# A change to a kernel

A Trainium2 kernel in raw Bass. Each change is traced through the code before it is run; then its result is given, and at the end why.

## The inputs

From the reference program:

~~~python
D_MODEL = 1024
BATCH = 1
SEQ = 512
DEPTH = 2
GRID_W = 64
CTX_LEN = 256
N_MIXERS = 2
N_SSD_LAYERS = (DEPTH + N_MIXERS - 1) // N_MIXERS
N_ATTN_LAYERS = DEPTH // N_MIXERS
EPS = 1e-6
SSD_EXPAND = 2
D_INNER = SSD_EXPAND * D_MODEL
SSD_HEADDIM = 64
SSD_HEADS = D_INNER // SSD_HEADDIM
SSD_GROUPS = 8
SSD_HPG = SSD_HEADS // SSD_GROUPS
D_STATE = 128
CONV_W = 5
SSD_CHUNK = 128
CONV_DIM = D_INNER + 2 * SSD_GROUPS * D_STATE
SSD_IN_DIM = 2 * D_INNER + 2 * SSD_GROUPS * D_STATE + 2 * SSD_HEADS
HEAD_DIM = 64
N_Q_HEADS = D_MODEL // HEAD_DIM
N_KV_HEADS = 4
Q_PER_KV = N_Q_HEADS // N_KV_HEADS
D_ATTN = N_Q_HEADS * HEAD_DIM
QKV_DIM = (N_Q_HEADS + 2 * N_KV_HEADS) * HEAD_DIM
ROPE_AXIS_DIM = HEAD_DIM // 2
ROPE_THETA = 10000.0
Q_BLOCK = 128
N_EXPERTS = 16
D_EXPERT = D_MODEL
EC_CAPACITY = 2
DEPTH_2 = 1
CHUNK = 64
N_MEM = 256
BRANCH_WIDTH = 512
N_BRANCH = 3
LRU_WIDTH = BRANCH_WIDTH
LRU_BLOCKS = 8
LRU_BLOCK = LRU_WIDTH // LRU_BLOCKS
CONV_WIDTH = 4
LRU_C = 8.0
def setup_inputs(seed=0):
    out = dict(first_inputs(seed))
    for name, value in second_inputs(seed + 1).items():
        if name != "x":
            out[name + "_2"] = value
    return out
def setup_inputs(seed=0):
    import zlib
    import numpy as np
    out = dict(_drawn_inputs(seed))
    spreads = {}
    factors = {'attn_q_norm_w': 8.0,
     'attn_k_norm_w': 8.0,
     'lru_b_a_2': 22.642,
     'lru_b_x_2': 8.0,
     'pool_scale_2': 4.909,
     'b_gate_2': 8.0,
     'g_mix_post_2': 3.454,
     'g_mem_pre_2': 4.44,
     'g_mem_kv_2': 2.959,
     'g_mem_post_2': 13.894,
     'g_ffn_pre_2': 11.422,
     'g_ffn_post_2': 22.021}
    for name, (base, spread) in spreads.items():
        noise = np.random.default_rng([zlib.crc32(name.encode()), seed]).standard_normal(out[name].shape)
        drawn = base * np.exp(spread * noise) if base else spread * noise
        out[name] = __import__('jax').numpy.asarray(drawn.astype(out[name].dtype))
    for name, factor in factors.items():
        out[name] = (out[name] * factor).astype(out[name].dtype)
    return out
~~~

## The kernel

This version passes the check below. Parts that the changes do not touch are left out, as marked.

~~~python
import itertools
from contextlib import ExitStack
import numpy as np
import concourse.bass as bass
from concourse import mybir
F32 = mybir.dt.float32
F32R = mybir.dt.float32r
BF16 = mybir.dt.bfloat16
ALU = mybir.AluOpType
ACT = mybir.ActivationFunctionType
AX = mybir.AxisListType
P = 128
D = 1024
KD = D // P
LAT, CTX = 512, 256
NL, NC = LAT // P, CTX // P
# ... lines 17 to 20 left out
DI = 2048
H = 32
# ... lines 23 to 30 left out
E = 16
# ... lines 32 to 39 left out
AREA = 34848
# ... lines 41 to 66 left out
        first, before = len(self.ends), self.marks
# ... lines 68 to 72 left out
        before, blocks_before, out = self.marks, self.blocks_p, []
# ... lines 74 to 86 left out
        k, ks, cols, _ = blocks[m]
# ... lines 88 to 96 left out
        k, ks, cols, _ = blocks[m]
# ... lines 98 to 154 left out
class Stage:
    def __init__(self, env, base):
        self.env = env
        self.at = base
    def __enter__(self):
        self.es = ExitStack()
        self.bank = self.env.sem_banks[self.env.stage % 2]
# ... lines 162 to 165 left out
    def sb(self, name, shape):
        size = int(np.prod(shape[1:]))
        self.at += size
        assert self.at <= AREA, (name, self.at)
        return carve(self.env, self.at - size, shape)
# ... lines 171 to 174 left out
    def sem(self, name):
        num = self.bank[self.n]
        self.n += 1
        return self.es.enter_context(self.env.nc.semaphore(f"{name}_{self.env.stage}", num))
# ... lines 179 to 196 left out
def carve_r(env, name, at, shape, dtype=F32R):
# ... lines 198 to 213 left out
def setup(env):
    nc, ins = env.nc, env.ins
    with Stage(env, 0) as st:
# ... lines 217 to 233 left out
        ps = env.ps
# ... lines 235 to 241 left out
        def _(pool):
            pool.memset(rows[:], 0.0).then_inc(masks, 1)
            pool.memset(env.ones[:], 1.0)
            pool.memset(env.ident[:], 0.0)
# ... lines 246 to 248 left out
            pool.affine_select(out=env.ident[:], in_=env.ident[:], compare_op=ALU.not_equal, fill=1.0,
# ... lines 250 to 257 left out
            pool.tensor_copy(env.ident_b[:], env.ident[:])
# ... lines 259 to 266 left out
        def _(pe):
            pe.wait_ge(masks, 2)
            pe.wait_ge(loaded, 16 * (len(pieces) + 1))
            for t in range(tiles):
                pe.transpose(ps[:, t, 0:P], rows[:, t, :], env.ident[:]).then_inc(turned, 1)
# ... lines 272 to 287 left out
def col(env, name, i=0):
    a = env.col_at[name] + i
    return env.cols[:, a:a + 1]
class Modulate:
    def __init__(self, env, st, chunks, banks, keep=()):
        self.env, self.chunks, self.banks, self.keep = env, chunks, banks, keep
# ... lines 294 to 311 left out
    def prepare(self, pool):
        pool.memset(self.cond, 0.0)
        pool.tensor_copy(self.pick, self.env.ident[:, 0:2])
        pool.drain()
        pool.tensor_copy(self.cond[:, :, 0:2], self.env.cond[:])
        for j in range(1, 4):
            pool.tensor_tensor(self.pick, self.pick, self.env.ident[:, 32 * j:32 * j + 2], ALU.add)
            pool.drain()
        pool.drain().then_inc(self.ready, 1)
    def products(self, pe, i, k):
        env, bank = self.env, self.banks[0]
# ... lines 323 to 328 left out
        for q in range(KD):
            j = 32 * (q % 4)
            mm = pe.matmul(env.ps[j:j + 32, bank, :], self.cond[:, q, :], w[:, q, :], start=q < 4, stop=q >= 4,
                           skip_group_check=True)
# ... lines 333 to 338 left out
    def sums(self, pe, i):
# ... lines 340 to 349 left out
    def turn(self, pe, i):
        pe.wait_ge(self.added, i + 1)
        for j in range(4):
            a = i * HALF + j * P
            tr = pe.transpose(self.env.ps[:, self.banks[1], 2 * j:2 * j + 2], self.rows[:, a:a + P], self.env.ident[0:2, 0:2])
        tr.then_inc(self.turned, 1)
    def file(self, dve, i):
        env, (layer, c) = self.env, self.chunks[i]
# ... lines 358 to 375 left out
def prologue(env, base, hT):
    ps, ring = env.ps, env.ring_
# ... lines 378 to 380 left out
    with Stage(env, base) as st:
# ... lines 382 to 384 left out
        ss, rstd = st.sb("mean_square", [P, NT]), st.sb("rstd", [P, NT])
# ... lines 386 to 401 left out
        def _(pe):
            def turn(n):
                o, m, u, k = groups[n]
                if n >= 4:
                    pe.wait_ge(out, n - 3)
                pe.wait_ge(scaled, (o + m) // P)
                for j in range(o // P, (o + m) // P):
                    a = j * P - o
                    tr = pe.transpose(ps[:, n % 4, a:a + P], x[:, j, k * P:(k + 1) * P], env.ident[:])
                tr.then_inc(turned, 1)
            for i in range(2):
                mod.products(pe, i, at[i])
                mod.sums(pe, i)
                mod.turn(pe, i)
            for n in range(4):
                turn(n)
            mod.products(pe, 2, at[2])
            for n in range(4, 6):
                turn(n)
            mod.sums(pe, 2)
            for n in range(6, 8):
                turn(n)
            mod.turn(pe, 2)
            mod.products(pe, 3, at[3])
            mod.sums(pe, 3)
            mod.turn(pe, 3)
            for n in range(8, len(groups)):
                turn(n)
        @block.scalar
        def _(act):
# ... lines 432 to 436 left out
            act.activation(rstd, ss, ACT.Sqrt).then_inc(rooted, 1)
# ... lines 438 to 440 left out
            for i in range(NT):
                act.activation(x[:, i, :], x[:, i, :], ACT.Copy, scale=rstd[:, i:i + 1]).then_inc(scaled, 1)
# ... lines 443 to 453 left out
        def _(dve):
# ... lines 455 to 457 left out
            dve.reciprocal(rstd, rstd).then_inc(inverse, 1)
# ... lines 459 to 474 left out
        mm = pe.matmul(out, a, b, start=start and n == 0, stop=stop and n == 2)
    return mm
def norm_turn(env, base, src, hT, groups, width=D, token_out=None, load=None, keep=None, ssd=False, ahead=()):
    parts = isinstance(hT, tuple)
    ps, ring = env.ps, env.ring_
    nt = sum(g[1] for g in groups)
    kd = width // P
    with Stage(env, base) as st:
# ... lines 483 to 489 left out
        rstd = st.sb("rstd", [P, nt])
# ... lines 491 to 495 left out
        whole = st.sb("features", [P, 2, HALF]) if parts else None
# ... lines 497 to 531 left out
        def _(act):
            for i in range(nt + 2):
# ... lines 534 to 541 left out
                if 1 <= i <= nt:
                    act.wait_ge(eps_in, i)
                    act.activation(rstd[:, i - 1:i], ss[:, i - 1:i], ACT.Sqrt).then_inc(rooted, 1)
                if ssd and i >= 2:
                    act.wait_ge(inverse, i - 1)
                    act.activation(xn[:, i - 2, :], src[:, t0 + i - 2, :], ACT.Copy, scale=rstd[:, i - 2:i - 1]).then_inc(scaled, 1)
            n = 0
            for gi, (_, m, sc, sh) in enumerate(groups):
                for k in range(kd):
                    if parts and not sh:
# ... lines 552 to 554 left out
                    elif parts:
# ... lines 556 to 567 left out
        def _(dve):
            for i in range(nt + 2):
# ... lines 570 to 579 left out
                if i >= 2:
                    dve.wait_ge(rooted, i - 1)
                    dve.reciprocal(rstd[:, i - 2:i - 1], rstd[:, i - 2:i - 1]).then_inc(inverse, 1)
                    if not ssd:
                        dve.drain()
                        dve.tensor_scalar(xn[:, i - 2, :], src[:, t0 + i - 2, :], rstd[:, i - 2:i - 1], None, ALU.mult).then_inc(scaled, 1)
            n = 0
            for gi, (_, m, sc, sh) in enumerate(groups):
                for k in range(kd):
                    if parts:
# ... lines 590 to 610 left out
        def _(pe):
            n = 0
            for first, m, _, _ in groups:
                pe.wait_ge(scaled, first - t0 + m)
                for k in range(kd):
# ... lines 616 to 619 left out
                    for j in range(m):
                        tr = pe.transpose(ps[:, n % 8, j * P:(j + 1) * P], xn[:, first - t0 + j, k * P:(k + 1) * P],
                                          env.ident[:])
# ... lines 623 to 640 left out
def ssd_project(env, t, base):
    ps, ring, ins = env.ps, env.ring_, env.ins
    nz, nx = DI // HALF, (DI + 2 * G * NS) // HALF
    ft = nx * 4
    with Stage(env, base) as st:
        tm = st.sb("token_major", [P, 2, TOK])
        zb = st.sb("silu_z", [P, 2, HALF])
        pad = st.sb("padded", [P, 2, PADW])
# ... lines 649 to 666 left out
        parts = [[(all_k, slice(0, 2 * H), 2)]] + [marked(HALF)] * nz + [[(all_k, slice(f * P, (f + 1) * P), 2) for f in range(4)]] * nx
        m0, b0, blocks = ring.marks, ring.blocks_p, []
        for n, chunk in enumerate(parts):
# ... lines 670 to 709 left out
        def _(pe):
# ... lines 711 to 717 left out
            for n in range(nz):
                for b in range(4):
# ... lines 720 to 722 left out
                    for i in range(NT):
# ... lines 724 to 726 left out
                        elif b == 0 and i == 4:
                            pe.wait_ge(out, 2)
                            for j in range(NT):
                                tr = pe.transpose(ps[:, 5, j * 2 * H:(j + 1) * 2 * H], sx[0:2 * H, 0, j * P:(j + 1) * P],
                                                  env.ident[0:2 * H, 0:2 * H])
# ... lines 732 to 743 left out
                    elif b == 2:
                        mod.sums(pe, n)
                    elif b == 3:
                        mod.turn(pe, n)
            g = g0
            def turn(f):
                pe.wait_ge(silu, f + 1)
                if f >= 1:
                    pe.wait_ge(filed, f)
                b = 4
                src = sx[:, f % 2, :]
                for i in range(NT):
                    tr = pe.transpose(ps[:, b + i // 4, (i % 4) * P:(i % 4 + 1) * P], src[:, i * P:(i + 1) * P], env.ident[:])
                tr.then_inc(turned, 1)
            for f in range(ft):
# ... lines 759 to 771 left out
                if 1 <= f <= 24:
                    turn(f - 1)
                n = nz + f // 4
                if n < mod.n:
                    if f % 4 == 1:
                        mod.products(pe, n, at[n])
                    elif f % 4 == 2:
                        mod.sums(pe, n)
                    elif f % 4 == 3:
                        mod.turn(pe, n)
# ... lines 782 to 872 left out
def ssd_scan(env, t, base):
    ps = env.ps
# ... lines 875 to 893 left out
    with Stage(env, base) as st:
# ... lines 895 to 905 left out
        ex = env.parts[:, 0, 0:6 * W4].rearrange("p (b d w) -> p b d w", b=3, d=2)
# ... lines 907 to 915 left out
        sums, sums_e, sums_v = st.sem("sums"), st.sem("sums_exp"), st.sem("sums_neg")
# ... lines 917 to 946 left out
        def _(pe):
            af = flat(t.a[:])
            for b, lhs in enumerate((env.tri[:, 0, :], env.tri[:, 1, :], env.tri[:, 2, :], env.tri[:, 3, :], env.ones[:])):
                mm = pe.matmul(ps[:, b, 0:NT * 2 * H], lhs, af, start=True, stop=True)
            mm.then_inc(sums, 1)
# ... lines 952 to 959 left out
            def front(u):
# ... lines 961 to 963 left out
                for d in range(2):
                    if 2 * u + d >= 3:
                        pe.wait_ge(exp_s, 2 * u + d - 2)
                    pe.matmul(spread_at(u, d), env.ident_b[:], env.mask_b[:, d:d + 1, :].broadcast_to([P, HPG, P]),
                              start=True, stop=False, skip_group_check=True)
                    k = d * G + g
                    pe.matmul(spread_at(u, d), sel[:, k:k + 1].broadcast_to([P, P]), acB[:, c, :], start=False, stop=True,
                              skip_group_check=True).then_inc(bc_s, 1)
# ... lines 972 to 1012 left out
        def _(act):
            act.activation(lndt, t.dt[:], ACT.Ln)
            act.wait_ge(sums, 1)
# ... lines 1016 to 1102 left out
        def _(dve):
            dve.tensor_reduce(blocks_, env.ident[:].rearrange("p (j h) -> p h j", h=HPG), AX.X, ALU.add)
            dve.tensor_reduce(picks, env.ident[:, 0:2 * H].rearrange("p (g h) -> p g h", h=HPG), AX.X, ALU.add)
            dve.drain()
            dve.tensor_reduce(y1[:, 0:2 * G], env.ident[:, 2 * H:P].rearrange("p (g h) -> p g h", h=HPG), AX.X, ALU.add)
# ... lines 1108 to 1159 left out
def project_add(env, base, X, hT, kd, gate=None, norm=None, load=None, out=None, ahead=None):
    ps, ring = env.ps, env.ring_
    nk = -(-kd // KD)
    with Stage(env, base) as st:
        spread = st.sb("row_weights", [P, D])
# ... lines 1165 to 1181 left out
        def _(sp):
            sp.dma_start(spread, (norm if gate is None else gate).partition_broadcast(P)).then_inc(row_in, 16)
# ... lines 1184 to 1206 left out
        def _(act):
# ... lines 1208 to 1215 left out
            if gate is None:
                act.activation(junk[:, 0:1], env.ones[:, 0:1], ACT.Sqrt)
# ... lines 1218 to 1231 left out
        def _(dve):
# ... lines 1233 to 1235 left out
            if gate is not None:
                for n in range(2):
                    h = slice(n * HALF, (n + 1) * HALF)
                    for j in range(NL):
                        dve.wait_ge(ring.done, closed(n, j))
                        dve.tensor_tensor(o[:, j % 2, h], ps[:, 4 * n + j, :], spread[:, h], ALU.mult)
# ... lines 1242 to 1247 left out
            def weigh(n, j):
                h = slice(n * HALF, (n + 1) * HALF)
                dve.wait_ge(squared, n * NL + j + 1)
                dve.tensor_tensor(o[:, j, h], ps[:, 4 * n + j, :], spread[:, h], ALU.mult)
# ... lines 1252 to 1264 left out
def gate_turn(env, base, y, rstd, parts):
    ps, ring = env.ps, env.ring_
    order = list(reversed(range(NT)))
    with Stage(env, base) as st:
# ... lines 1269 to 1274 left out
        bank = lambda p, b: ps[:, 4 * (p % 2) + b, :]
# ... lines 1276 to 1283 left out
        def _(dve):
            def lows(p):
                for b in range(4):
                    dve.wait_ge(high, 4 * p + b + 1)
                    hi, lo = (quad(x, b) for x in parts[order[p]])
                    dve.tensor_tensor(lo, bank(p, b), hi, ALU.subtract).then_inc(low, 1)
# ... lines 1290 to 1296 left out
            dve.tensor_scalar(rstd, rstd, EPS, None, ALU.add).then_inc(eps_in, 1)
            dve.wait_ge(rooted, 1)
            dve.reciprocal(rstd, rstd)
        @block.scalar
        def _(act):
            for p, i in enumerate(order):
                act.wait_ge(gated, p + 1)
                act.drain()
                act.activation(zb[:, p % 2, :], y[:, i, :], ACT.Square, scale=float(DI) ** -0.5,
                               accum_out=rstd[:, i:i + 1]).then_inc(squared, 1)
                for b in range(4):
                    act.wait_ge(turned, 4 * p + b + 1)
                    act.activation(quad(parts[i][0], b), bank(p, b), ACT.Copy).then_inc(high, 1)
            act.wait_ge(eps_in, 1)
            act.activation(rstd, rstd, ACT.Sqrt).then_inc(rooted, 1)
        @block.tensor
        def _(pe):
            for p, i in enumerate(order):
                pe.wait_ge(gated, p + 1)
                for b in range(4):
                    if p >= 2:
                        pe.wait_ge(low, 4 * (p - 2) + b + 1)
                    for k in range(4):
                        a = (4 * b + k) * P
                        tr = pe.transpose(bank(p, b)[:, k * P:(k + 1) * P], y[:, i, a:a + P], env.ident[:])
                    tr.then_inc(turned, 1)
def ssd_out(env, base, X, rstd, parts, gates, load):
    ps, ring = env.ps, env.ring_
    kd, pairs = 2 * KD, KD
    per = pairs - 1 + NT
    with Stage(env, base) as st:
# ... lines 1328 to 1345 left out
        def _(pe):
            for m, (_, ks, cols, _) in enumerate(cuts):
# ... lines 1348 to 1350 left out
                for i in range(NT):
                    if n == 1 and q == 0:
                        pe.wait_ge(out, i + 1)
                    for k in (2 * q, 2 * q + 1):
                        mm = products(pe, ps[:, i, :], tuple(x[:, k, :] for x in parts[i]), (hi[:, k % 2, :], lo[:, k % 2, :]),
# ... lines 1356 to 1370 left out
        def _(dve):
# ... lines 1372 to 1379 left out
            def leave(n):
                h = slice(n * HALF, (n + 1) * HALF)
                for i in range(NT):
                    dve.wait_ge(ring.done, m0 + n * per + pairs + i)
                    dve.scalar_tensor_tensor(o[:, i % 2, :], ps[:, i, :], rstd[:, i:i + 1], rows[:, int(i >= NL), h],
                                             ALU.mult, ALU.mult).then_inc(out, 1)
                    dve.drain()
                    dve.tensor_tensor(X[:, i, h], X[:, i, h], o[:, i % 2, :], ALU.add)
            for m in range(pairs + CUTS - 1):
                low(m)
            dve.wait_ge(rows_in, 16 * len(gates))
            dve.wait_ge(x_in, 16 * len(load))
            leave(0)
            for m in range(pairs + CUTS - 1, 2 * pairs):
                low(m)
            leave(1)
def dispatch(env, layer, X, nt, start, top):
    ps = env.ps
    segs = [(0, NL)] + ([(NL, NC)] if nt > NL else [])
    rows = 16 if nt == NL else 48
    rounds = PICK[0] // 8
    with Stage(env, nt * D) as st:
        xT = st.sb("features", [P, KD, nt * P])
# ... lines 1403 to 1409 stand in the diff
        mx, sm = st.sb("row_max", [P, nt]), st.sb("row_sum", [P, nt])
        aff = st.sb("affinities", [P, NL, rows])
        left = [st.sb(f"left_to_pick{i}", [rows, LAT]) for i in range(2)]
        val = st.sb("picked_values", [rows, PICK[0]])
        twice = [st.sb(f"{n}_twice", [rows, 2, m]) for m in PICK for n in ("index", "value")]
        at_u = st.sb("picked_index", [rows, PICK[0]]).bitcast(mybir.dt.uint32)
        assert st.at <= top
        w_in, squared, eps_in, rooted = st.sem("router_in"), st.sem("squared"), st.sem("eps_in"), st.sem("rooted")
        inverse, stored, kept = st.sem("rstd_ready"), st.sem("rows_stored"), st.sem("sum_kept")
        scaled = st.sem("rows_scaled")
# ... lines 1420 to 1427 stand in the diff
            sp.dma_start(env.sum_dram[layer][0:nt * P, :].rearrange("(t p) d -> p t d", p=P), X[:, 0:nt, :]).then_inc(kept, 16)
            start(sp)
            sp.wait_ge(stored, 16 * nt)
# ... lines 1431 to 1436 stand in the diff
            def turn(i):
                for h in range(2):
                    b = 2 * (i % 3) + h
                    if i >= 3:
                        pe.wait_ge((out_a, out_v)[h], i - 2)
                    for k in range(4):
# ... lines 1443 to 1466 stand in the diff
                tr = pe.transpose(ps[0:rows, 0, i * P:(i + 1) * P], aff[:, i, :], env.ident[:])
            tr.then_inc(by_expert, 1)
            pe.wait_ge(picked, 1)
            for q, x in enumerate(twice[0:2 * len(segs)]):
                tr = pe.transpose(ps[0:2 * PICK[q // 2], 1, 64 * q:64 * q + rows], x.rearrange("p n s -> p (n s)"),
                                  env.ident[0:rows, 0:rows])
            tr.then_inc(by_slot, 1)
        @block.scalar
        def _(act):
            for i in range(nt):
                act.wait_ge(turned, 2 * i + 1)
                act.activation(xT[:, 0:4, i * P:(i + 1) * P], ps[:, 2 * (i % 3), :].rearrange("p (k t) -> p k t", k=4),
                               ACT.Copy).then_inc(out_a, 1)
                act.drain()
                act.activation(junk, X[:, i, :], ACT.Square, scale=float(D) ** -0.5, accum_out=ss[:, i:i + 1]).then_inc(squared, 1)
            act.wait_ge(eps_in, 1)
            act.activation(rstd, ss, ACT.Sqrt).then_inc(rooted, 1)
            act.wait_ge(centred, 1)
            act.activation(lg, lg, ACT.Exp).then_inc(exped, 1)
            act.wait_ge(turned, 2 * nt)
            act.wait_ge(kept, 16)
            for i in range(nt):
                act.activation(X[:, i, :], X[:, i, :], ACT.Copy, scale=rstd[:, i:i + 1]).then_inc(scaled, 1)
                act.wait_ge(scaled, i + 1)
                act.dma_start(env.xn_dram[layer][i * P:(i + 1) * P, :], X[:, i, :]).then_inc(stored, 16)
        @block.vector
        def _(dve):
            def out(i):
                dve.wait_ge(turned, 2 * i + 2)
                dve.tensor_copy(xT[:, 4:8, i * P:(i + 1) * P],
# ... lines 1497 to 1509 stand in the diff
            n = len(segs)
            dve.tensor_copy(shift[:, 0:n, :], ps[:, 7, 0:n * E].rearrange("p (u e) -> p u e", e=E))
            dve.wait_ge(rooted, 1)
            dve.reciprocal(rstd, rstd).then_inc(inverse, 1)
# ... lines 1514 to 1520 stand in the diff
            dve.drain()
            dve.tensor_reduce(mx, lg, AX.X, ALU.max)
            dve.drain()
            dve.tensor_tensor(lg, lg, spread(mx), ALU.subtract).then_inc(centred, 1)
            dve.wait_ge(exped, 1)
            dve.tensor_reduce(sm, lg, AX.X, ALU.add)
            dve.drain()
            dve.reciprocal(mx, sm)
            dve.drain()
            dve.wait_ge(cleared, 1)
            for u, (o, m) in enumerate(segs):
                last = dve.tensor_tensor(aff[:, 0:m, 32 * u:32 * u + E], lg[:, o:o + m, :],
                                         mx[:, o:o + m].unsqueeze(2).broadcast_to([P, m, E]), ALU.mult)
            dve.drain().then_inc(aff_s, 1)
            dve.wait_ge(by_expert, 1)
            a, b = left
            dve.tensor_copy(a, ps[0:rows, 0, :])
            dve.drain()
            for r in range(rounds):
                s = slice(8 * r, 8 * r + 8)
                dve.max(val[:, s], a)
# ... lines 1542 to 1548 left out
            for q, x in enumerate(twice[0:2 * len(segs)]):
# ... lines 1550 to 1554 left out
            dve.tensor_copy(env.picks[0:m, :], ps[0:m, 1, 0:E])
            if nt > NL:
                dve.tensor_scalar(env.picks[m:PICKS, :], ps[0:r, 1, 160:160 + E], float(LAT), None, ALU.add)
            for n in range(2):
                dve.tensor_scalar(env.spots[n * m:(n + 1) * m, :], ps[n * m:(n + 1) * m, 1, 0:E], 2.0, float(n), ALU.mult, ALU.add)
            dve.tensor_copy(env.gates[:], ps[:, 1, 64:64 + E])
            if nt > NL:
                for n in range(2):
                    dve.tensor_scalar(env.spots_c[n * r:(n + 1) * r, :], ps[n * r:(n + 1) * r, 1, 160:160 + E], 2.0,
                                      float(2 * LAT + n), ALU.mult, ALU.add)
                dve.tensor_copy(env.gates_c[:], ps[0:2 * r, 1, 224:224 + E])
def experts_columns(env, layer, X, nt, stream):
    ps, ring = env.ps, env.ring_
    L, R = PICK
    ctx = nt > NL
    segs = [(0, L)] + ([(L, R)] if ctx else [])
    S = sum(m for _, m in segs)
    with Stage(env, 0) as st:
# ... lines 1573 to 1584 left out
        g0, a0, a1 = layer * 16 * (E // 2), layer * 32 * E, 32 if ctx else 16
# ... lines 1586 to 1600 left out
        def _(sp):
# ... lines 1602 to 1606 left out
            stream.load_to(sp, CHUNKS * E)
            for n in range(CHUNKS * E - len(stream.slots), CHUNKS * E):
# ... lines 1609 to 1612 left out
            sp.wait_ge(added, a0 + a1 * E)
# ... lines 1614 to 1617 left out
        def _(pool):
# ... lines 1619 to 1627 left out
            for e in range(E):
# ... lines 1629 to 1637 left out
                if e + 2 < E:
                    gather(e + 2)
        @block.tensor
        def _(pe):
            def groups(bank, n, xs, ws, first, last):
                for i, (x, w) in enumerate(zip(xs, ws)):
                    mm = pe.matmul(ps[i * n:(i + 1) * n, bank, :], x, w, start=first, stop=last, skip_group_check=True)
                return mm
            def turn_gathered(e):
                pe.wait_ge(gathered[e % 2], g0 + 16 * (e // 2 + 1))
                for k in range(KD):
                    tr = pe.transpose(ps[:, T + k // 4, k % 4 * S:(k % 4 + 1) * S], rows_in[e % 2][:, k * P:(k + 1) * P],
                                      env.ident[0:S, 0:S])
# ... lines 1651 to 1678 left out
            for e in range(E):
# ... lines 1680 to 1686 left out
                if e + 1 < E:
                    turn_gathered(e + 1)
                if ctx:
                    pe.wait_ge(hc_s, e + 1)
                    for j in range(4):
                        tr = pe.transpose(ps[:, C, j * 2 * R:(j + 1) * 2 * R], sc[:, j * P:(j + 1) * P], env.ident[0:2 * R, 0:2 * R])
                    tr.then_inc(tc_s, 1)
                pe.wait_ge(h_s, e + 1)
                for j in range(4):
                    tr = pe.transpose(ps[:, G, j * P:(j + 1) * P], h[:, j * P:(j + 1) * P], env.ident[:])
# ... lines 1697 to 1717 left out
        def _(act):
            def gathered_out(e):
                act.wait_ge(turned, e + 1)
                for k in range(KD):
                    for u, (o, m) in enumerate(segs):
# ... lines 1723 to 1728 left out
            for e in range(E):
# ... lines 1730 to 1737 left out
                if e + 1 < E:
# ... lines 1739 to 1743 left out
        def _(dve):
            dve.wait_ge(g2_in, a1 * 2)
            for e in range(E):
# ... lines 1747 to 1764 left out
def expert_stream(env, layer):
    area = [carve(env, AREA - (i + 1) * SLOT, [P, SLOT]) for i in range(6)]
    ring = [env.ring[:, (env.moe_at[layer] + c) % SLOTS, :] for c in range(SLOTS)]
    slots = area[:3] + ring + [env.parts[:, i, :] for i in range(2)] + area[3:]
# ... lines 1769 to 1773 left out
def project(env, base, jobs, mix=None):
    ps, ring = env.ps, env.ring_
    with Stage(env, base) as st:
# ... lines 1777 to 1781 left out
        if mix is not None:
            sums = [st.sb(f"window_sum{i}", [P, PAD15 + LAT]) for i in range(2)]
# ... lines 1784 to 1802 left out
        def _(dve):
# ... lines 1804 to 1829 left out
            for g in range(4):
                dve.wait_ge(left, 9 + g)
                src, step = mix.pool[:, g, :], 1
                for r in range(g + 1):
                    dst = sums[r % 2]
# ... lines 1835 to 1893 left out
def attend_masked_pairs(env, base, q, k, v, mask, oT, scale):
    ps = env.ps
    n_units, n_pairs = 4 * NL, 4
    with Stage(env, base) as st:
        prob, pT = st.sb("probabilities", [P, 2, 2, LAT]), st.sb("probabilities_turned", [P, 2, 2, LAT])
        spread = st.sb("inverses_spread", [P, 2, 2 * P])
# ... lines 1900 to 1906 left out
        both = lambda n: ps[:, 2 * (n % 2):2 * (n % 2) + 2, 0:keys(n)]
# ... lines 1908 to 1912 left out
        def _(pe):
            def scores(n):
# ... lines 1915 to 1918 left out
                for r in range(2):
                    pe.matmul(both(n)[:, r, :], env.ident_b[:], mask[:, t, 0:m], start=True, stop=False, skip_group_check=True)
                for r in range(2):
                    mm = pe.matmul(both(n)[:, r, :], q[rows[r], p, t * P:(t + 1) * P], k[rows[r], 0:m], start=False, stop=True,
                                   skip_group_check=True)
                mm.then_inc(score, 1)
            def turn(n):
                for r in range(2):
                    pe.wait_ge(exped, 2 * n + r + 1)
                    for t in range(tiles(n)):
                        w = slice(t * P, (t + 1) * P)
                        tr = pe.transpose(both(n)[:, r, w], prob[:, n % 2, r, w], env.ident[:])
                    tr.then_inc(turned, 1)
            def output(n):
# ... lines 1933 to 1937 left out
                for t in range(tiles(n)):
                    for r in range(2):
                        pe.matmul(ps[rows[r], 6 + m % 2, a:a + P], v[:, t, :], pT[:, n % 2, r, t * P:(t + 1) * P], start=t == 0,
                                  stop=t == tiles(n) - 1, skip_group_check=True)
                pe.wait_ge(inverse, n + 1)
                for r in range(2):
                    mm = pe.matmul(ps[rows[r], 6 + m % 2, 2 * P + a:3 * P + a], stat[:, n % 4, 3, r:r + 1].broadcast_to([P, HD]),
                                   env.ident[:], start=True, stop=True, skip_group_check=True)
# ... lines 1946 to 1948 left out
            for n in range(n_units):
                if n + 1 < n_units:
                    scores(n + 1)
                turn(n)
# ... lines 1953 to 1971 left out
        def _(dve):
            def maxima(n):
                dve.wait_ge(score, n + 1)
                dve.tensor_reduce(stat[:, n % 4, 0, :], both(n), AX.X, ALU.max)
# ... lines 1976 to 1983 left out
            def scale_out(m):
                dve.wait_ge(outs, m + 1)
                b, a = ps[:, 6 + m % 2, :], m % 2 * 2 * P
                dve.tensor_copy(spread[:, m % 2, :], b[:, 2 * P:4 * P])
                dve.drain()
                dve.tensor_tensor(oT[:, m // 2, a:a + 2 * P], b[:, 0:2 * P], spread[:, m % 2, :], ALU.mult).then_inc(scaled, 1)
# ... lines 1990 to 1998 left out
def attend_heads(env, base, heads, keys, scale, width):
    ps = env.ps
    kt, n_steps = keys // P, NL * len(heads)
    with Stage(env, base) as st:
# ... lines 2003 to 2020 left out
        def _(pe):
# ... lines 2022 to 2031 left out
            def turn_probabilities(n):
# ... lines 2033 to 2037 left out
                for t in range(kt):
                    tr = pe.transpose(ps[:, 4 + t // 4, (t % 4) * P:(t % 4 + 1) * P], prob[:, n % 2, t * P:(t + 1) * P], env.ident[:])
# ... lines 2040 to 2082 left out
        def _(dve):
# ... lines 2084 to 2097 left out
            def maximum(n):
                dve.wait_ge(score, n + 1)
                s = ps[:, 2 * (n % 2):2 * (n % 2) + 2, :].rearrange("p a b -> p (a b)")[:, 0:keys]
                dve.tensor_reduce(stat[:, n % 4, 0:1], s, AX.X, ALU.max)
# ... lines 2102 to 2112 left out
def attend_pairs(env, base, pairs, keys, scale):
    ps = env.ps
    kt = keys // P
    n_units = NL * len(pairs)
    with Stage(env, base) as st:
# ... lines 2118 to 2141 left out
        def _(pe):
            def scores(n):
# ... lines 2144 to 2148 left out
                for r, a, b in ((0, HALF, keys), (1, 2 * keys - HALF, 2 * keys), (0, 0, HALF), (1, keys, 2 * keys - HALF)):
                    if (r, a) == (0, 0):
                        pe.wait_ge(middle, n + 1)
                    mm = pe.matmul(spot(n, a, b), qs[r][:, i], ks[r][:, a - r * keys:b - r * keys], start=True, stop=True,
                                   skip_group_check=True)
# ... lines 2154 to 2156 left out
            def turn(n):
                for t in range(2 * kt):
                    if t == 0:
                        pe.wait_ge(exped, 2 * n + 1)
                    if t == 4:
                        pe.wait_ge(exped, 2 * n + 2)
                    tr = pe.transpose(spot(n, t * P, (t + 1) * P), prob[:, n % 2, t * P:(t + 1) * P], env.ident[:])
                    if t % 4 == 3:
                        tr.then_inc(turned, 1)
            def output(n):
# ... lines 2167 to 2173 left out
                for t in range(kt):
                    for r in range(2):
                        b = r * keys + t * P
                        pe.matmul(ps[rows[r], 6 + m % 2, a:a + P], vs[t], pT[:, n % 2, b:b + P], start=t == 0, stop=t == kt - 1,
                                  skip_group_check=True)
                pe.wait_ge(inverse, n + 1)
                for r in range(2):
                    mm = pe.matmul(ps[rows[r], 6 + m % 2, 2 * P + a:3 * P + a], one(n, r, 3).broadcast_to([P, HD]), env.ident[:],
                                   start=True, stop=True, skip_group_check=True)
# ... lines 2183 to 2185 left out
            for n in range(n_units):
                if n + 1 < n_units:
                    scores(n + 1)
                turn(n)
# ... lines 2190 to 2219 left out
        def _(dve):
            def maxima(n):
                dve.wait_ge(score, n + 1)
                dve.tensor_reduce(stat[:, 2 * (n % 4):2 * (n % 4) + 2, 0], spot(n, 0, 2 * keys).rearrange("p (r k) -> p r k", r=2),
                                  AX.X, ALU.max)
# ... lines 2225 to 2260 left out
def project_qkv(env, base, q, kv, h, qT, kT):
    ps, ins, ring = env.ps, env.ins, env.ring_
# ... lines 2263 to 2265 left out
    with Stage(env, base) as st:
# ... lines 2267 to 2273 left out
        turned, out_a, out_v = st.sem("turned"), st.sem("turned_copied_by_act"), st.sem("turned_copied_by_dve")
# ... lines 2275 to 2289 left out
        flow = lambda n: (out_a, acts(n + 1)) if by_act[n] else (out_v, n + 1 - acts(n + 1))
# ... lines 2291 to 2293 left out
        def evacuate(eng, n):
            dst = kT[:, turns[n][1], :] if turns[n][0] is kv else qT[:, turns[n][1], :]
            eng.wait_ge(turned, n + 1)
            if by_act[n]:
                eng.activation(dst, turned_at(n), ACT.Copy).then_inc(out_a, 1)
            else:
                eng.tensor_copy(dst, turned_at(n)).then_inc(out_v, 1)
# ... lines 2301 to 2319 left out
        def _(pe):
            def turn(n):
                src, j, nt = turns[n]
                if n < 3:
                    pe.wait_ge(left, NT + 2 * NL)
                else:
                    pe.wait_ge(*flow(n - 3))
                pe.wait_ge(ready, 1 if src is kv else 2 + j // 4)
                v = turned_at(n)
                for t in range(nt):
                    w = slice(t * P, (t + 1) * P)
                    if src is kv:
                        for r in range(2):
                            tr = pe.matmul(v[r * HD:(r + 1) * HD, w], kv[:, t, j * HD:(j + 1) * HD], env.ident[:], start=True, stop=True,
                                           skip_group_check=True)
                    else:
                        tr = pe.transpose(v[:, w], q[:, t, j * P:(j + 1) * P], env.ident[:])
                tr.then_inc(turned, 1)
            m = 0
            for j, (_, _, nt) in enumerate(jobs):
                for b in range(4):
# ... lines 2341 to 2352 left out
                    if j >= 1 and b % 2 == 0:
                        mod.sums(pe, 2 * j - 2 + b // 2)
                    if b % 2 == 1 and j + b > 1:
                        if j >= 1:
                            mod.turn(pe, 2 * j - 2 + b // 2)
                        mod.products(pe, 2 * j - 1 + b // 2, at_mod[2 * j - 1 + b // 2])
            turn(0)
            turn(1)
            mod.sums(pe, 4)
            turn(2)
            turn(3)
            mod.turn(pe, 4)
            mod.products(pe, 5, at_mod[5])
            turn(4)
            turn(5)
            mod.sums(pe, 5)
            turn(6)
            turn(7)
            mod.turn(pe, 5)
            for i in (6, 7):
                mod.products(pe, i, at_mod[i])
                mod.sums(pe, i)
                mod.turn(pe, i)
            for n in range(8, 12):
                turn(n)
# ... lines 2378 to 2411 left out
        def _(dve):
# ... lines 2413 to 2417 left out
            def scale(j, x, nt, nh, wait):
# ... lines 2419 to 2424 left out
                dve.tensor_reduce(r, sq[:, 0:n * HD].rearrange("p (n e) -> p n e", e=HD), AX.X, ALU.add)
# ... lines 2426 to 2511 left out
    def __init__(self, env, st, h, chunks, banks, bufs, gs=None):
        ring = env.ring_
        self.env, self.h, self.chunks, self.banks, self.bufs = env, h, chunks, banks, bufs
# ... lines 2515 to 2556 left out
def recurrence(env, base, wg, ua, softplus, gate, yT, h, chunks, vT, v, wi):
    ps, ins = env.ps, env.ins
    with Stage(env, base) as st:
# ... lines 2560 to 2562 left out
        sums, sig, th, done = st.sem("gate_sums"), st.sem("sigmoids"), st.sem("tanh_sqrt"), st.sem("tile_done")
# ... lines 2564 to 2574 left out
        def _(pe):
            for c in range(4):
# ... lines 2577 to 2584 left out
                mm.then_inc(sums, 1)
            for t in range(NL):
                pe.transpose(ps[:, 6, t * HD:(t + 1) * HD], vT[HD:P, t * P:(t + 1) * P], env.ident[HD:P, HD:P])
                tr = pe.transpose(ps[:, 7, t * 8:(t + 1) * 8], vT[0:8, t * P:(t + 1) * P], env.ident[0:8, 0:8])
# ... lines 2589 to 2592 left out
        def _(act):
            gates.highs(act, 0)
            for pair in ((0, 1), (2, 3)):
                for c in pair:
                    act.wait_ge(sums, c + 1)
# ... lines 2598 to 2633 left out
def index_masks(env, base, qi, ki, wi, mask, pooled, yT, r, h, chunks):
    ps = env.ps
    heads, chunk, top_k = 8, 64, 128
    with Stage(env, base) as st:
        both = st.sb("scores_and_left_to_pick", [P, 2, 2, LAT])
# ... lines 2639 to 2643 left out
        logit, relu, used = st.sem("logits"), st.sem("relu_done"), st.sem("relu_used")
# ... lines 2645 to 2652 left out
        def _(pe):
            def logits(t):
                for h in range(heads):
                    n = heads * t + h
                    if n >= 4:
                        pe.wait_ge(relu, n - 3)
                    b = slice((h % 2) * 64, (h % 2 + 1) * 64)
                    pe.matmul(ps[:, n % 4, 0:(t + 1) * P], qi[b, h // 2, t * P:(t + 1) * P], ki[b, 0:(t + 1) * P],
                              start=True, stop=True).then_inc(logit, 1)
            for t, units in enumerate(((0, 2), (2, 3), (3, 7), (7, gates.n))):
                logits(t)
# ... lines 2664 to 2724 left out
    ps, ring = env.ps, env.ring_
# ... lines 2726 to 2777 left out
    ps, ring = env.ps, env.ring_
# ... lines 2779 to 2831 left out
def build(nc, ins, out):
    env = Env()
    env.nc, env.ins, env.out, env.stage, env.col_at = nc, ins, out, 0, {}
    def dram(name, shape):
        return nc.dram_tensor(name, shape, F32).ap()
    env.mod_dram = dram("mod_rows_dram", (2, 2, 6 * D))
    env.gate_dram = dram("gate_dram", (24, P, LAT))
    env.rows_dram = dram("rows_dram", (NL, P, D))
    env.xn_dram = [dram(f"normed_rows{i}", (n, D)) for i, n in enumerate((TOK, LAT))]
    env.sum_dram = [dram(f"summed_rows{i}", (n, D)) for i, n in enumerate((TOK, LAT))]
    env.z_dram = dram("z_dram", (NT, P, DI))
    env.x_dram = dram("x_dram", (NT, P, DI))
    env.b_dram = dram("b_dram", (NT, P, G * NS))
    env.bt_dram = dram("bt_dram", (P, G, TOK))
    env.ct_dram = dram("ct_dram", (P, G, TOK))
    def kview(w, cols):
        return w[:, cols].rearrange("(k p) n -> p k n", p=P)
    with ExitStack() as es:
        sb = lambda name, shape: es.enter_context(nc.sbuf_tensor(name, shape, F32))
        env.tiles, env.area_at = 0, -(-nc.sbuf_base // 32) * 32
        env.area = sb("area", [P, AREA])
        env.ring = sb("ring", [P, SLOTS, SLOT])
        env.parts_at = -(-nc.sbuf_base // 32) * 32
        env.parts = sb("weight_parts", [P, 2, CUTS * CUT])
        env.hi = nc.alloc_sbuf_tensor_at("weights_high", [P, CUTS, CUT], F32R, offset=env.parts_at)
        env.lo = nc.alloc_sbuf_tensor_at("weights_low", [P, CUTS, CUT], F32R, offset=env.parts_at + 4 * CUTS * CUT)
        env.cols = sb("param_columns", [P, 3 * P])
        env.ident, env.ones, env.iota = sb("identity", [P, P]), sb("ones", [P, P]), sb("iota", [P, 16])
        env.picks = es.enter_context(nc.sbuf_tensor("picked_rows", [PICKS, E], mybir.dt.uint32))
        env.gates, env.gates_c = sb("picked_gates", [P, E]), sb("picked_context_gates", [2 * PICK[1], E])
        env.spots = es.enter_context(nc.sbuf_tensor("picked_half_rows", [P, E], mybir.dt.uint32))
        env.spots_c = es.enter_context(nc.sbuf_tensor("picked_context_half_rows", [2 * PICK[1], E], mybir.dt.uint32))
        env.ident_b = es.enter_context(nc.sbuf_tensor("identity_bf16", [P, P], BF16))
        env.mask_b = es.enter_context(nc.sbuf_tensor("order_mask", [P, 2, P], BF16))
        env.tri = sb("triangles", [P, 4, P])
        env.cond, env.modc = sb("conditions", [P, KD, 2]), sb("modulation_columns", [P, 4, 2, KD])
        env.dtb, env.zero = sb("dt_bias", [P, 2 * H]), sb("zero", [P, 8])
        env.ps = es.enter_context(nc.psum_tensor("ps", [P, 8, HALF], F32))
        env.landed = [es.enter_context(nc.semaphore(f"slot{i}_landed")) for i in range(SLOTS)]
        env.marks = es.enter_context(nc.semaphore("matmul_marks"))
        env.mod_used, env.mods = es.enter_context(nc.semaphore("mod_chunks_used")), 0
        env.x0_in = es.enter_context(nc.semaphore("first_rows_in"))
        env.cut_sems = [es.enter_context(nc.semaphore(n)) for n in ("low_parts_by_pool", "high_parts_by_marks")]
        env.streamed = [[es.enter_context(nc.semaphore(f"layer{n}_chunk{i}_landed")) for i in range(SLOTS + 2 + 6)] for n in range(2)]
        env.gathered = [es.enter_context(nc.semaphore(f"{n}_rows_gathered")) for n in ("even", "odd")]
        env.added = es.enter_context(nc.semaphore("expert_rows_added"))
        banks = []
        for b in range(2):
            held = ExitStack()
            nums = [held.enter_context(nc.semaphore(f"bank{b}_{i}")).num for i in range(32)]
            banks.append((held, nums))
        env.sem_banks = [nums for _, nums in banks]
        for held, _ in banks:
# ... lines 2885 to 2921 left out
        env.ring_, env.moe_at = Ring(env, chunks), moe_at
        env.ring_.limit = moe_at[0]
        X = carve(env, 0, [P, NT, D])
# ... lines 2925 to 2932 left out
        env.x0, env.xin = carve(env, b1, [P, NT, D]), [src for _, src in xin]
# ... lines 2934 to 2941 left out
        top, rstd = NT * D + NT * 2 * DI, carve(env, AREA - 8, [P, NT])
# ... lines 2943 to 2962 left out
        project_add(env, at, X, oT, KD, gate=env.mod_dram[1, 0, 2 * D:3 * D], ahead=lambda sp: stream.load_to(sp, SLOTS + 1))
# ... lines 2964 to 3025 left out
        project_add(env, at, X, oT, 4, norm=ins["g_mem_post_2"][0])
# ... lines 3027 to 3061 left out
~~~

## The check

Each version is built for the chip and then run in the instruction-level simulator with its race detector on. The run must end, and the outputs must be finite and agree with the reference within bounds. A version can fail by a data race, a semaphore race, a deadlock, NaN or inf, wrong values, a read of memory that it has not written, or a refusal by the build. The simulator fills memory that was never written with NaN and refuses most reads of bytes that still belong to an earlier tile.

## Change 1, to the kernel above

~~~diff
--- before.py
+++ after.py
@@ -1403,7 +1403,8 @@
         junk = st.sb("squares", [P, D])
         ss, rstd = st.sb("mean_square", [P, nt]), st.sb("rstd", [P, nt])
         rw = st.sb("router_w", [P, KD, E])
-        rws = st.sb("router_scaled", [P, 2, KD, E])
+        rws = st.sb("router_scaled", [P, 2, KD, 32])
+        quarters, gather_sum = st.sb("quarter_logits", [P, nt * P]), st.sb("gather_sum", [P, E])
         rwb = st.sb("router_shifted", [P, 2, KD, E])
         shift = st.sb("logit_shift", [P, 2, E])
         lg = st.sb("logits", [P, nt, E])
@@ -1420,8 +1421,10 @@
         turned, out_a, out_v = st.sem("turned"), st.sem("even_halves_out"), st.sem("odd_halves_out")
         router, shifted, logit = st.sem("router_ready"), st.sem("shift_summed"), st.sem("logits_done")
         centred, exped, cleared, aff_s = st.sem("centred"), st.sem("exp_done"), st.sem("affinities_cleared"), st.sem("aff_ready")
+        padded, sums, sums_out = st.sem("router_padded"), st.sem("quarters_summed"), st.sem("quarters_out")
         by_expert, picked, by_slot = st.sem("aff_turned"), st.sem("picks_ready"), st.sem("picks_turned")
         block = st.block()
+        parts = [(0, 6, 0, NL)] + ([(1, 0, 0, NC)] if nt > NL else [])
         @block.sync
         def _(sp):
             sp.dma_start(rw, env.ins["moe_router_w"][layer].rearrange("(k p) e -> p k e", p=P)).then_inc(w_in, 16)
@@ -1431,6 +1434,7 @@
             sp.wait_ge(kept, 16)
         @block.gpsimd
         def _(pool):
+            pool.memset(rws, 0.0).then_inc(padded, 1)
             pool.memset(aff, -1.0).then_inc(cleared, 1)
         @block.tensor
         def _(pe):
@@ -1443,24 +1447,36 @@
                         a = (4 * h + k) * P
                         tr = pe.transpose(ps[:, b, k * P:(k + 1) * P], X[:, i, a:a + P], env.ident[:])
                     tr.then_inc(turned, 1)
-            def logits(i):
-                pe.wait_ge(out_a, i + 1)
-                pe.wait_ge(out_v, i + 1)
-                for k in range(KD):
-                    mm = pe.matmul(ps[:, 6, i * E:(i + 1) * E], xT[:, k, i * P:(i + 1) * P], rws[:, int(i >= NL), k, :],
-                                   start=k == 0, stop=k == KD - 1)
-                return mm
-            turn(0)
-            turn(1)
+            def quarter_logits(u):
+                _, bank, col_, m = parts[u]
+                o = u * NL * P
+                pe.wait_ge(out_a, u * NL + m)
+                pe.wait_ge(out_v, u * NL + m)
+                for r in range(2):
+                    for g in range(4):
+                        k = 4 * r + g
+                        mm = pe.matmul(ps[32 * g:32 * g + 32, bank, col_:col_ + m * P], rws[:, u, k, :], xT[:, k, o:o + m * P],
+                                       start=r == 0, stop=r == 1, skip_group_check=True)
+                mm.then_inc(sums, 1)
+            for i in range(3):
+                turn(i)
             pe.wait_ge(router, 1)
-            for u in range(len(segs)):
-                for k in range(KD):
-                    mm = pe.matmul(ps[:, 7, u * E:(u + 1) * E], env.ones[:], rwb[:, u, k, :], start=k == 0, stop=k == KD - 1)
+            n = len(segs)
+            for k in range(KD):
+                mm = pe.matmul(ps[:, 7, 0:n * E], env.ones[:], rwb[:, 0:n, k, :], start=k == 0, stop=k == KD - 1)
             mm.then_inc(shifted, 1)
-            for i in range(nt):
-                if i + 2 < nt:
-                    turn(i + 2)
-                mm = logits(i)
+            for i in range(3, min(nt, NL + 1)):
+                turn(i)
+            quarter_logits(0)
+            for i in range(NL + 1, nt):
+                turn(i)
+            if n > 1:
+                quarter_logits(1)
+            for u, _, _, m in parts:
+                pe.wait_ge(sums_out, u + 1)
+                for i in range(u * NL, u * NL + m):
+                    mm = pe.matmul(ps[:, 1, i * E:(i + 1) * E], quarters[:, i * P:(i + 1) * P], gather_sum,
+                                   start=True, stop=True)
             mm.then_inc(logit, 1)
             pe.wait_ge(aff_s, 1)
             for i in range(NL):
@@ -1497,13 +1513,24 @@
                                 ps[:, 2 * (i % 3) + 1, :].rearrange("p (k t) -> p k t", k=4)).then_inc(out_v, 1)
             out(0)
             dve.wait_ge(w_in, 16)
+            dve.wait_ge(padded, 1)
             for u in range(len(segs)):
                 spread = lambda q: env.modc[:, q, u, :].unsqueeze(2).broadcast_to([P, KD, E])
-                dve.tensor_tensor(rws[:, u, :, :], rw, spread(3), ALU.mult)
+                dve.tensor_tensor(rws[:, u, :, 0:E], rw, spread(3), ALU.mult)
                 dve.tensor_tensor(rwb[:, u, :, :], rw, spread(2), ALU.mult)
+            dve.tensor_reduce(gather_sum, env.ident[:].rearrange("p (g c) -> p c g", g=4)[:, 0:E, :], AX.X, ALU.add)
             dve.drain().then_inc(router, 1)
-            for i in range(1, nt):
+            def quarters_out(u):
+                _, bank, col_, m = parts[u]
+                dve.wait_ge(sums, u + 1)
+                dve.tensor_copy(quarters[:, u * NL * P:(u * NL + m) * P], ps[:, bank, col_:col_ + m * P]).then_inc(sums_out, 1)
+            for i in range(1, min(nt, NL + 1)):
                 out(i)
+            quarters_out(0)
+            for i in range(NL + 1, nt):
+                out(i)
+            if nt > NL:
+                quarters_out(1)
             dve.wait_ge(squared, nt)
             dve.tensor_scalar(ss, ss, EPS, None, ALU.add).then_inc(eps_in, 1)
             dve.wait_ge(shifted, 1)
@@ -1514,7 +1541,7 @@
             dve.drain()
             dve.wait_ge(logit, 1)
             spread = lambda v: v.unsqueeze(2).broadcast_to([P, nt, E])
-            dve.tensor_tensor(lg, ps[:, 6, 0:nt * E].rearrange("p (i e) -> p i e", e=E), spread(rstd), ALU.mult)
+            dve.tensor_tensor(lg, ps[:, 1, 0:nt * E].rearrange("p (i e) -> p i e", e=E), spread(rstd), ALU.mult)
             dve.drain()
             for u, (o, m) in enumerate(segs):
                 dve.tensor_tensor(lg[:, o:o + m, :], lg[:, o:o + m, :], shift[:, u:u + 1, :].broadcast_to([P, m, E]), ALU.add)
~~~

### Trace

1. Hunks in order.
- `rws` widens from E=16 to 32 columns per k. New tiles are `quarters` [P, nt*P] and `gather_sum` [P, 16].
- New semaphores are `padded`, `sums` and `sums_out`. `parts` is (u, bank, column, tiles): (0,6,0,4), and (1,0,0,2) when nt=6.
- Pool gains a memset of `rws`.
- PE: `logits(i)` becomes `quarter_logits(u)`, the turns are regrouped, the bank 7 shift products are merged, and a gather product goes into bank 1.
- DVE gains the `padded` wait, a strided `rws` write, the `gather_sum` reduce and `quarters_out`.
- `lg` now reads bank 1 instead of bank 6.

2. Space, nt=6, in fp32 words. Base is 6144 and xT adds 6144, giving 12288. junk 1024, ss and rstd 12, rw 128, rws 512, quarters 768, gather_sum 16, rwb 256, shift 32, lg 96, mx and sm 12, aff 192 and left 1024 reach 16360. With PICK taken as (64, 32), the last tiles add about 512, giving 16872. Growth is 256+768+16 = 1040 words. AREA is 34848. `top` is passed by left-out lines. Four stream slots at the top of the area, at 8*512 words each, would leave 18464. No overflow is shown.

3. Semaphores. A bank holds 32 numbers. `dispatch` names 8, then 3, 3, 4, the new 3, and 3, so 24. They fit.

4. Padding. Who writes columns 16..31 of `rws`? `pool.memset(rws, 0.0).then_inc(padded, 1)` does. DVE executes `dve.wait_ge(padded, 1)` before writing `rws[:, u, :, 0:E]`, so the memset cannot land on top of DVE data. The output view is [P,8,16] with step 32, against inputs [P,8,16]. PE reads after `router`, which sits on `dve.drain()`. NaN in the pad is excluded.

5. `gather_sum`. The identity viewed as (g c), g=4, c=32, is permuted to [P,32,4] and cut to [P,16,4]. The reduce gives 1 at row p, column e exactly when p%32 == e with e<16. Rows with p%32≥16 are all zero. It precedes the same drain, so `router` covers it.

6. Turns, nt=6. Turns 0,1,2 use banks 0..5 without waits. DVE's `out(0)` needs turned≥2, then it builds the router weights. PE waits `router`, and nothing before `router` depends on later PE work. Turn 3 uses banks 0,1 and needs out_a≥1 and out_v≥1. Turn 4 uses banks 2,3 and needs 2.

7. `quarter_logits(0)` waits out_a≥4 and out_v≥4. ACT drains all even halves independently. DVE's loop `range(1, 5)` does out(1)..out(4), needing turned up to 10; PE has issued turns 0..4 by then. DVE then waits `sums`≥1, which PE gives. PE's turn(5) waits out_a≥3 and out_v≥3, already met. DVE does `out(5)` at turned≥12. `quarter_logits(1)` waits 6 and 6, and DVE then waits sums≥2. No cycle forms.

8. nt=4. Turns run 0..3, `range(5, 4)` is empty, parts has one entry, and DVE runs out(1)..out(3). The wait is 4 and 4, and sums=1. The gather covers tiles 0..3. This closes as well.

9. Quarter products. The stationary is `rws[:, u, k, :]`, [128,32]. The moving operand is xT [128,512] (u=1: columns 512..767, 256 wide). The output is partitions 32g..32g+31 of bank 6, exactly one 2 KiB bank. This is the form `Modulate.products` uses with `ps[j:j+32, bank, :]`. For g=0, k=0 starts and k=4 adds; for g=3, k=3 starts and k=7 adds. Does g=1's start wipe g=0's bits? The Trainium skill's PSUM page states that the clear covers the bank times the quadrants written, and that groups in different quadrants are independent. The pair k=g and k=4+g survives. `sums` is on the last matmul, and the TensorE page says matmuls complete in program order.

10. Bank 0 for segment 1. Its last turn was i=3, h=0, read by ACT's out of tile 3. out_a≥6 orders that read before the write. DVE's copy of bank 0 columns 0:256 is ordered by sums≥2. ACT reads no more PSUM after out_a=6.

11. Bank 1 for the gather. Its last user was turn 3, h=1, read by DVE and covered by out_v≥4 (or 6). While gather u=0 writes bank 1, DVE may be copying bank 0, a different bank. Each gather matmul has `start=True` in disjoint 16-column pieces and nothing accumulates, so repeated bit clears are harmless.

12. Gather values. The stationary `quarters[:, i*P:(i+1)*P]` is [128 (g,c), 128 tokens] and the moving is [128,16], so the output [tokens,16] sums the four quarters: all eight k. Context tiles 4,5 read columns 512..767, filled by `quarters_out(1)` and awaited by sums_out≥2. All rows of `quarters` are written, pad rows as zero. `lg` reads 0:nt*16, all written. The rounding order changes slightly, all in fp32; a pick at a near tie could change, but no systematic error appears.

13. Merged shift product. The output is `ps[:, 7, 0:n*E]` and the moving operand is `rwb[:, 0:n, k, :]`, [P,n,16] with a stride between u. The counts match, 32 or 16, and the order (u e) is what the later rearrange of bank 7 reads. Could the builder want equal ranks? The spread product passes a three-dimensional moving operand, `mask_b[:, d:d+1, :].broadcast_to([P, HPG, P])`, but the shape of its output `spread_at` is left out. The operand itself is representable; a rank check remains unseen.

14. Later reuse. Bank 0 gets the `aff` transposes after `aff_s`, beyond all DVE reads of banks 0 and 1. Bank 1 gets `twice` after `picked`, also past the `lg` read. ACT overwrites X only after turned≥2*nt, which still counts every transpose. Removing `logits(i)` removed its out_a/out_v waits, and `quarter_logits` restates them at the segment's final count.

15. Names. `parts`, `sums` and `n` inside the engine functions do not shadow anything that `turn` or `out` uses. `spread` is still redefined before the `lg` use.

16. Weighing. No data race, cycle, unwritten read or wrong index was found. The riskiest new access is reuse of banks 0 and 1 for context quarters and gathered logits, closed by `pe.wait_ge(out_a, u * NL + m)` and its out_v twin. The residual doubts are the moving operand's rank in the shift product and the unseen `top`. The forecast is a pass.

Verdict before the run: it passes the check (chance of passing: 88 in 100).

### Result

The version passed the check. It also gave the right result on a Trainium2 chip.

## Why change 1 passed

A near version failed with a data race:

~~~text
PsumBankConflict: PSUM bank conflict (core 0): DVE READ(ps) and the earlier PE WRITE(ps) both use PSUM bank 7, partitions 0-31, and nothing orders them: the earlier instruction is PE instruction #3926 and engine DVE is only synchronized with PE instructions through #3922.
Prior Instruction I-9012 :  PE Matmult out=[dt.float32@ps_set+3984:[[4096, 128], [1, 16]]] in=[dt.float32@area_set+14732:[[34848, 128], [1, 16]], dt.float32@area_set+14348:[[34848, 128], [1, 128]]] start_tensor_calc=True stop_tensor_calc=True tile_size=(128, 128) tile_position=(0, 0) 
[cut]
~~~

From that version to this one:

~~~diff
--- before.py
+++ after.py
@@ -1425,6 +1425,5 @@
         by_expert, picked, by_slot = st.sem("aff_turned"), st.sem("picks_ready"), st.sem("picks_turned")
         block = st.block()
-        parts = [(0, 6, 0, NL)] + ([(1, 7, 64, NC)] if nt > NL else [])
-        at_logits = 352
+        parts = [(0, 6, 0, NL)] + ([(1, 0, 0, NC)] if nt > NL else [])
         @block.sync
         def _(sp):
@@ -1477,5 +1476,5 @@
                 pe.wait_ge(sums_out, u + 1)
                 for i in range(u * NL, u * NL + m):
-                    mm = pe.matmul(ps[:, 7, at_logits + i * E:at_logits + (i + 1) * E], quarters[:, i * P:(i + 1) * P], gather_sum,
+                    mm = pe.matmul(ps[:, 1, i * E:(i + 1) * E], quarters[:, i * P:(i + 1) * P], gather_sum,
                                    start=True, stop=True)
             mm.then_inc(logit, 1)
@@ -1543,5 +1542,5 @@
             dve.wait_ge(logit, 1)
             spread = lambda v: v.unsqueeze(2).broadcast_to([P, nt, E])
-            dve.tensor_tensor(lg, ps[:, 7, at_logits:at_logits + nt * E].rearrange("p (i e) -> p i e", e=E), spread(rstd), ALU.mult)
+            dve.tensor_tensor(lg, ps[:, 1, 0:nt * E].rearrange("p (i e) -> p i e", e=E), spread(rstd), ALU.mult)
             dve.drain()
             for u, (o, m) in enumerate(segs):
~~~

The tightest place is the gather. With nt=6, PE needs only `pe.wait_ge(sums_out, u + 1)` at 1 to start tiles 0 to 3, while DVE may still run `quarters_out(1)` or read `shift` from bank 7. Three regions are therefore live at once: context quarters, gathered logits and shift. This version keeps them apart: `(1, 0, 0, NC)` is bank 0, the gather writes `ps[:, 1, ...]`, and bank 7 holds only the shift sums, finished before `shifted`. Banks 0 and 1 are free because `quarter_logits(1)` waits for `out_a` and `out_v` at 6.

The near version put all three in bank 7. The message's write at 3984 is 7*512+400, which is 352+3*16, gather tile 3. Its operands at 14732 and 14348 give a `quarters` tile of 768 words, so nt=6. The DVE read is not named; likely it is `quarters_out(1)` or the `shift` copy. Both follow waits on PE work issued before the gather, and neither waits for the gather.

The deciding rule is the Trainium skill's PSUM rule: two engines may not use one bank and quadrant at once, even at disjoint columns. The message enforces the same.

The trace in hindsight. The forecast was right. Steps 10 and 11 decided it: bank 0 for context quarters, bank 1 for the gather, both released by the segment-1 waits, and `lg` read only after `logit`. Step 11 names only the copy of bank 0 beside the gather; the `shift` read of bank 7 can overlap it too, harmlessly. Step 2's sums hold, and the message's addresses, 14348-3*128=13964 and 13964+768=14732, confirm its layout up to `gather_sum`. Step 2 assumed `PICK` and the slot size, and `top` is left out. The pass settles that `top` assert and step 13's doubt over the rank of `rwb[:, 0:n, k, :]`.

To carry over. When a change places a new matmul result in PSUM, list every read or write by another engine in its bank and quadrant that may still be pending when it is written, and give the result a different bank or quadrant unless the two are ordered, as by a wait; disjoint columns of one bank and quadrant do not help.
